# A change to a kernel

A Trainium2 kernel in raw Bass for eight cores. Each change is traced through the code before it is run; then its result is given, and at the end why.

## The inputs

From the reference program:

~~~python
D_MODEL = 2048
BATCH = 4
SEQ = 2048
DEPTH = 2
D_MIX = D_MODEL
D_BRANCH = D_MIX // 4
RWKV_HEAD = 64
RWKV_HEADS = D_BRANCH // RWKV_HEAD
RWKV_LORA_W = 64
RWKV_LORA_A = 64
RWKV_GN_EPS = 64e-5
ATT_HEAD = 64
ATT_Q_HEADS = D_BRANCH // ATT_HEAD
ATT_KV_HEADS = 2
ATT_GROUP = ATT_Q_HEADS // ATT_KV_HEADS
WINDOW = 128
ATT_BLOCK = WINDOW
NEG_INF = -1e30
POOL_WINDOWS = (2, 4, 8, 16)
POOL_GROUPS = len(POOL_WINDOWS)
POOL_CH = D_BRANCH // POOL_GROUPS
SGU_CHUNK = 128
SGU_GROUPS = 4
SGU_CH = D_BRANCH // SGU_GROUPS
LN_EPS = 1e-5
NORM_EPS = 1e-6
A_COLS = 3 * D_BRANCH + RWKV_LORA_W + RWKV_LORA_A
B_COLS = D_BRANCH + 2 * ATT_KV_HEADS * ATT_HEAD
C_COLS = D_BRANCH
D_COLS = 2 * D_BRANCH
G_COLS = D_MIX
D_IN = A_COLS + B_COLS + C_COLS + D_COLS + G_COLS
SPLITS = (A_COLS, A_COLS + B_COLS, A_COLS + B_COLS + C_COLS, A_COLS + B_COLS + C_COLS + D_COLS)
def setup_inputs(seed: int = 0) -> dict:
    key = jax.random.key(seed)
    ks = jax.random.split(key, 24)
    L = DEPTH
    nrm = lambda k, shape, s: jax.random.normal(k, shape, jnp.float32) * s
    return {
        'x': nrm(ks[0], (BATCH, SEQ, D_MODEL), 1.0),
        'pre_norm_w': 1.0 + nrm(ks[1], (L, D_MODEL), 0.02),
        'post_norm_w': 1.0 + nrm(ks[2], (L, D_MODEL), 0.02),
        'w_in': nrm(ks[3], (L, D_MODEL, D_IN), D_MODEL ** -0.5),
        'shift_mu': jax.random.uniform(ks[4], (L, A_COLS), jnp.float32),
        'rwkv_w0': jax.random.uniform(ks[5], (L, D_BRANCH), jnp.float32, -4.0, 1.0),
        'rwkv_w_up': nrm(ks[6], (L, RWKV_LORA_W, D_BRANCH), 0.1),
        'rwkv_a0': nrm(ks[7], (L, D_BRANCH), 0.1),
        'rwkv_a_up': nrm(ks[8], (L, RWKV_LORA_A, D_BRANCH), 0.1),
        'rwkv_k_k': 0.85 + nrm(ks[9], (L, D_BRANCH), 0.02),
        'rwkv_k_a': 1.0 + nrm(ks[10], (L, D_BRANCH), 0.02),
        'rwkv_r_k': nrm(ks[11], (L, RWKV_HEADS, RWKV_HEAD), 0.1),
        'rwkv_ln_w': 1.0 + nrm(ks[12], (L, D_BRANCH), 0.02),
        'rwkv_ln_b': nrm(ks[13], (L, D_BRANCH), 0.02),
        'attn_sinks': nrm(ks[14], (L, ATT_Q_HEADS), 0.5),
        'pool_w': nrm(ks[15], (L, POOL_GROUPS, POOL_CH, POOL_CH), POOL_CH ** -0.5),
        'pool_scale': 1.0 + nrm(ks[16], (L, D_BRANCH), 0.02),
        'sgu_norm_w': 1.0 + nrm(ks[17], (L, D_BRANCH), 0.02),
        'sgu_w': nrm(ks[18], (L, SGU_GROUPS, SGU_CHUNK, SGU_CHUNK), 0.5 * SGU_CHUNK ** -0.5),
        'sgu_b': 1.0 + nrm(ks[19], (L, SGU_GROUPS, SGU_CHUNK), 0.02),
        'w_out': nrm(ks[20], (L, D_MIX, D_MODEL), D_MIX ** -0.5),
    }
~~~

## The kernel

This version passes the check below. Parts that the changes do not touch are left out, as marked.

~~~python
import contextlib
import numpy as np
import ml_dtypes
import concourse.bass as bass
import concourse.mybir as mybir
from concourse.bass_utils import run_bass_kernel_spmd
F32 = mybir.dt.float32
BF16 = mybir.dt.bfloat16
AF = mybir.ActivationFunctionType
ALU = mybir.AluOpType
AX = mybir.AxisListType
D = 2048
SEQ = 2048
TB = 512
C0 = -0.6065306597126334
GN_EPS = 64e-5
LN_EPS = 1e-5
NORM_EPS = 1e-6
L = 2
NEG = -1e30
UNITS = [("F", 0, 0), ("F", 1, 0), ("F", 2, 0), ("S", 0, 1), ("F", 3, 0), ("S", 1, 1), ("R", 2, 1), ("R", 3, 1)]
NU = len(UNITS)
ROWS = {0: (0, 1024), 1: (1024, 2048)}
def lay(u):
    return UNITS[u][2]
def full(u):
    return UNITS[u][0] != "S"
def unit(kinds, block, layer):
    return [u for u in range(NU) if UNITS[u][0] in kinds and UNITS[u][1:] == (block, layer)][0]
def beside_light(u):
# ... lines 31 to 36 stand in the diff
            return v
    return -1
NT = 72
# ... lines 40 to 63 left out
    GCOLS["O%d" % _i] = (256 * _i, 256)
GNAMES = list(GCOLS)
for _i in range(5):
# ... lines 67 to 73 stand in the diff
def window(w):
    s = [[] for _ in range(NT)]
    small = [[] for _ in range(NT)]
    def put(t, u, *stage):
        if ok(u) and (full(u) or stage[0] not in FULL_ONLY):
            (s if stage[0] in CHAIN else small)[t].append((stage[0], u) + stage[1:])
# ... lines 80 to 98 left out
    for p, u, t in ((2, w, 2), (3, w, 11), (0, w + 1, 48), (1, w + 1, 56)):
        put(t + (1 if w < 0 and p == 0 else 2 * (p == 0)), u, "lora", p)
        for i, at in enumerate((3, 4) if w >= 0 else (0, 0) if p else (1, 1)):
            put(t + at, u, "pa", p, i)
        for i, at in enumerate((5, 6, 7)):
            put(t + at, u, "pb", p, i)
        put(t + 8 + 2 * (w < 0 and p == 0), u, "pc", p)
    put(49 if w >= 0 else 48, w + 1, "lo")
# ... lines 107 to 125 stand in the diff
    elif light:
        pre = ((20, 23, 24, 25), (20, 24, 26, 27), (25 + gat, 28, 29, 30), (27 + gat, 30, 31, 32))
    else:
        pre = ((33, 36, 37, 38), (35, 38, 41, 42), (39 + 2 * gat, 41 + 2 * gat, 42 + 2 * gat, 43 + 2 * gat), (42 + gat, 44 + gat, 45 + gat, 46 + gat))
    for i, (a, b, c, d) in enumerate(pre):
        put(a, w + 1, "ldn", i)
        put(b, w + 1, "n1", i)
        put(c, w + 1, "n2", i)
# ... lines 134 to 156 left out
def dense(w):
    back, light = ok(w - 1) and full(w - 1), ok(w) and not full(w)
    gat = ok(w + 1) and UNITS[w + 1][0] == "R"
    r = lambda t: t if back else 0
    d = [(w, "A2a", 2, 0, 5), (w, "A2b", 1, 0, 9), (w - 1, "GA1", 2, 3, 5), (w, "A3a", 2, 10, 14), (w, "A3b", 1, 10, 18)]
    if w < NU:
        d += [(w - 1, "O%d" % i, 2, 6, 39 if light else 25) for i in range(8)]
    else:
# ... lines 165 to 172 stand in the diff
    return [x for x in d if ok(x[0])]
def parts(u, g, c):
    if full(u):
# ... lines 176 to 291 left out
    def put(name, v):
        cb[:, slice(*CB[name])] = v
# ... lines 294 to 330 left out
        self.sem = stack.enter_context(nc.semaphore("s_" + name))
        self.n = 0
        self.at = {}
    def hit(self, *step):
        self.n += self.by
        self.at[step] = self.n
        return self.sem, self.by
    def mark(self, *step):
        self.at[step] = self.n
# ... lines 340 to 343 left out
    def wait_ge(self, sig, *step):
        n = sig.at.get(step, 0)
        if n > self.past.get(sig.name, 0):
            self.e.wait_ge(sig.sem, n)
            self.past[sig.name] = n
# ... lines 349 to 357 left out
def build():
    nc = bass.Bass("TRN2", target_bir_lowering=False)
    stack = contextlib.ExitStack()
    def din(name, shape, dt=F32):
        return nc.dram_tensor(name, list(shape), dt, kind="ExternalInput").ap()
    x_d = din("x", [SEQ, D])
# ... lines 364 to 366 left out
    postw_d = din("post_norm_w", [L, D])
# ... lines 368 to 381 left out
    out_d = nc.dram_tensor("out", [1024, D], F32, kind="ExternalOutput").ap()
    wsc = nc.dram_tensor("wsc", [L, len(GNAMES), 128, 16 * 256], BF16).ap()
    xs_d = [nc.dram_tensor("xs%d" % i, [1024, D], F32).ap() for i in range(2)]
    def sb(name, shape, dt=F32, stk=stack):
        return stk.enter_context(nc.sbuf_tensor("s_" + name, list(shape), dt))
    hT = [sb("hT%d" % i, [128, 16, TB], BF16) for i in range(2)]
    yT = sb("yT", [128, 16, TB], BF16)
    wbuf = [sb("wbuf%d" % i, [128, 16 * 256], BF16) for i in range(NW)]
# ... lines 390 to 396 stand in the diff
    nhalf = sb("nhalf", [128, 8])
    sk = sb("sk", [128, L * 8])
# ... lines 399 to 409 left out
    pw = sb("pw", [128, D])
    nsm = sb("nsm", [128, 8, 4])
# ... lines 412 to 419 left out
    bv = [sb("bv%d" % p, [128, TB], BF16) for p in range(4)]
# ... lines 421 to 426 left out
    LR = [sb("LR%d" % i, [128, 2, 2, 256], BF16) for i in range(2)]
# ... lines 428 to 448 left out
    with contextlib.ExitStack() as st:
        xt = [sb("xt%d" % i, [128, D], F32, st) for i in range(2)]
    tr, tk_, tv, tw, tcs, tav, te = [sb("t_" + n, [128, TB]) for n in ("r", "k", "v", "w", "cs", "av", "e")]
    rkp = sb("rkp", [128, TB], BF16)
    sq = sb("sq", [128, TB], BF16)
# ... lines 454 to 470 left out
    S0, S1, S2, PA, PB = PS[0:5]
    PR = PS[5:8]
# ... lines 473 to 481 stand in the diff
    def pc(u, off, n=1):
        l = lay(u)
        return pcol[:, l * NPC + off: l * NPC + off + n]
    def dc(u, off, n=1):
        l = lay(u)
        return dcol[:, l * NDC + off: l * NDC + off + n]
    SIGS = []
    def sig(name, by=1):
        s = Sig(nc, stack, name, by)
        SIGS.append(s)
        return s
    p_ch, a_ch, v_ch = sig("pe_chunk"), sig("act_chunk"), sig("dve_chunk")
    p_ln, a_ln, v_ln, g_ln = sig("pe_lane"), sig("act_lane"), sig("dve_lane"), sig("pool_lane")
    p_pr, a_pr, v_pr = sig("pe_prep"), sig("act_prep"), sig("dve_prep")
    p_at, a_at, v_at, g_at = sig("pe_att"), sig("act_att"), sig("dve_att"), sig("pool_att")
    p_nm, a_nm, v_nm, g_nm = sig("pe_norm"), sig("act_norm"), sig("dve_norm"), sig("pool_norm")
    p_pl, a_pl, v_pl, g_pl = sig("pe_pool"), sig("act_pool"), sig("dve_pool"), sig("pool_pool")
    p_sg, v_sg, g_sg = sig("pe_sgu"), sig("dve_sgu"), sig("pool_sgu")
    v_set, g_set = sig("dve_set"), sig("pool_set")
    d_cb, d_cst, d_wl, d_stg = sig("dma_bf16_const", 16), sig("dma_const", 16), sig("dma_lora", 16), sig("dma_stage", 16)
# ... lines 502 to 513 stand in the diff
    def wait_bank(q, *user):
        if LASTUSE[user] is None:
            return
# ... lines 517 to 522 stand in the diff
        elif k == "LW":
            q.wait_ge(a_pr, *a, "sgw")
        elif k == "LA":
            q.wait_ge(a_pr, *a, "av")
        elif k == "SS":
            q.wait_ge(v_pr, *a, "bmax")
        elif k == "BO":
            q.wait_ge(v_pr, *a, "bv")
# ... lines 531 to 538 left out
        elif k == "NT":
            q.wait_ge(a_nm, *a, "hT")
        elif k == "bd":
            q.wait_ge(a_pl, *a, "pd")
        elif k == "pm":
            q.wait_ge(v_pl, *a, "y")
        elif k == "sg":
            q.wait_ge(v_sg, *a, "s")
# ... lines 547 to 555 stand in the diff
        W = GCOLS[g][1]
        wt = wbuf[j % NW][:, 0:16 * W].rearrange("p (k n) -> p k n", k=16)
        if part == 0:
            q.wait_ge(d_cast[j % NW], j)
            q.wait_ge(d_w[j % NW], j)
            if g[0] in "OP":
                q.wait_ge(v_ch, u, "GA1", 1)
# ... lines 563 to 565 left out
        P = bank("ch", u, g, c)
# ... lines 567 to 580 left out
        elif g[0] in "OPCV":
            src = yT if g[0] in "OP" else h
# ... lines 583 to 618 left out
    def pe_lane(q, kind, u, g, k=0):
# ... lines 620 to 626 left out
        if kind == "ltrb":
            q.wait_ge(v_pr, u, pr[1], "B")
            for e_, P in ((0, PA), (1, PB)):
# ... lines 630 to 634 left out
                rows = slice(e_ * 64, (e_ + 1) * 64)
# ... lines 636 to 728 left out
    def pe_att(q, kind, u, i, g=0, e_=0):
# ... lines 730 to 732 left out
        if kind == "S":
# ... lines 734 to 742 left out
            P = bank("S", u, i, g, e_)
# ... lines 744 to 757 left out
        elif kind == "T":
            q.wait_ge(a_at, u, i, g, 1, "x")
            wait_bank(q, "T", u, i, g)
            P = bank("T", u, i, g)[:, :].bitcast(BF16)
# ... lines 762 to 767 left out
        elif kind == "V":
# ... lines 769 to 771 left out
            P = bank("V", u, i)
# ... lines 773 to 783 left out
        elif kind == "OT":
            q.wait_ge(v_at, u, i, "ot")
            wait_bank(q, "OT", u, i)
            P = bank("OT", u, i)[:, :].bitcast(BF16)
# ... lines 788 to 790 left out
    def pe_norm(q, u, i):
        q.wait_ge(v_nm, u, i, "xn")
        xb = xin(u, i).bitcast(BF16)
        for h in range(2):
            wait_bank(q, "NT", u, i, h)
            P = bank("NT", u, i, h)[:, :].bitcast(BF16)
# ... lines 797 to 800 left out
    def pe_pool(q, kind, u, g):
        e, l = q.e, lay(u)
        if kind == "bd":
            q.wait_ge(a_ch, u, "C1", 1)
            wait_bank(q, "bd", u, g)
            P = bank("bd", u, g)
# ... lines 807 to 863 left out
    def act_chunk(q, u, g, c):
        e, par = q.e, u % 2
        P = bank("ch", u, g, c)
# ... lines 867 to 877 left out
        elif g[0] == "A" or (g, c) == ("X0", 0):
            ci, dst = shift_of(g, c)
# ... lines 880 to 901 left out
        elif g[0] == "C":
            q.wait_ge(v_nm, before(u), 1, "o3")
            h0 = int(g[1]) * 256
            e.copy(out=ztok[:, 2 * c:2 * c + 2, h0:h0 + 256], in_=P[:, :].rearrange("p (a n) -> p a n", a=2)).then_inc(*a_ch.hit(u, g, c))
        elif g[0] == "V":
            q.wait_ge(v_nm, before(u), 3, "o3")
            h0 = int(g[1]) * 256
            e.activation(out=vraw[:, 2 * c:2 * c + 2, h0:h0 + 256], in_=P[:, :].rearrange("p (a n) -> p a n", a=2), func=AF.Gelu).then_inc(*a_ch.hit(u, g, c))
        elif g[0] == "U":
            q.wait_ge(v_nm, before(u), 3, "o3")
            e.activation(out=ug[2 * int(g[1]) + c][:, :], in_=P[:, :], func=AF.Gelu).then_inc(*a_ch.hit(u, g, c))
        elif g[0] == "G":
            n = GN[u, g, c]
# ... lines 915 to 927 stand in the diff
        e = q.e
        if kind == "lo":
            q.wait_ge(v_ch, u, "X0", 0)
            q.wait_ge(p_pr, u - 1, 3, "w")
            e.activation(out=lora_t[0:64, :], in_=tr[0:64, :], func=AF.Tanh).then_inc(*a_pr.hit(u, "lora"))
# ... lines 933 to 961 left out
    def act_lane(q, kind, u, g, k=0):
# ... lines 963 to 980 left out
    def act_att(q, kind, u, i, g=0, e_=0):
        e = q.e
        alone = first(u) and i == 0
        if kind == "S":
            P = bank("S", u, i, g, e_)
# ... lines 986 to 989 left out
            for cc in range(2):
                h = 4 * g + 2 * cc + e_
                c0 = 128 if alone else 0
                ins = e.activation(out=Pt[e_][:, cc, c0:256], in_=P[:, cc * 256 + c0:(cc + 1) * 256], func=AF.Exp, bias=nm[i % 2][:, h:h + 1],
                                   accum_out=sm[i % 2][:, h:h + 1])
# ... lines 995 to 1007 left out
        elif kind == "OT":
            q.wait_ge(p_at, u, i, "OT")
            wait_yT(q, u)
            e.copy(out=yT[:, 4:8, i * 128:(i + 1) * 128], in_=bank("OT", u, i)[:, :].bitcast(BF16)[:, 0:512].rearrange("p (c t) -> p c t", c=4))\
                .then_inc(*a_at.hit(u, i, "y"))
    def act_norm(q, kind, u, i):
# ... lines 1014 to 1031 stand in the diff
            else:
                junk = hT[u % 2][:, :, i * 128:(i + 1) * 128]
            e.activation(out=junk, in_=src.rearrange("p (k t) -> p k t", k=16), func=AF.Square, scale=float(D) ** -0.5,
                         accum_out=nsm[:, n, 0:1]).then_inc(*a_nm.hit(u, i, kind))
        elif kind == "n3":
            for h in range(2):
                q.wait_ge(p_nm, u, i, h)
                q.wait_ge(a_nm, u, i, "n1")
# ... lines 1040 to 1082 left out
    def dve_chunk(q, u, g, c):
        e, l = q.e, lay(u)
        P = bank("ch", u, g, c)
# ... lines 1086 to 1089 left out
        elif g[0] == "A" or (g, c) == ("X0", 0):
            ci, dst = shift_of(g, c)
            out = dst
            q.wait_ge(a_ch, u, g, c)
# ... lines 1094 to 1097 left out
            mu0 = dc(u, MUF + ci) if u and full(u) and not full(before(u, layer=True)) else pc(u, MU + ci)
            e.scalar_tensor_tensor(out=out[:, 0:1], in0=carry[:, l, ci:ci + 1], scalar=mu0, in1=dst[:, 0:1], op0=ALU.mult, op1=ALU.add)\
                .then_inc(*v_ch.hit(u, g, c, "c0"))
# ... lines 1101 to 1106 stand in the diff
            k = "ABCD".index(g[1]) * 4 + h
            q.wait_ge(a_ch, u, g, c)
            if g[1] == "A":
                q.wait_ge(v_ln, (u, 3 + 4 * int(g[2])), "yt")
                wait_yT(q, u)
                e.scalar_tensor_tensor(out=yT[:, k, :], in0=bv[h][:, :], scalar=pc(u, LNB + h), in1=sgt[n % 2][:, :], op0=ALU.add, op1=ALU.mult)\
                    .then_inc(*v_ch.hit(u, g, c))
# ... lines 1114 to 1121 left out
    def dve_prep(q, kind, u, p=0, half=0):
        e = q.e
        if kind == "lo":
            q.wait_ge(v_ch, u, "X0", 0)
            q.wait_ge(p_pr, u - 1, 3, "a")
            e.tensor_copy(out=lora_t[64:128, :], in_=tr[64:128, :]).then_inc(*v_pr.hit(u, "lora"))
            return
        pp = prevP(u, p)
        if kind == "pa" and half == 0:
            q.wait_ge(a_pr, u, p, "sgw")
# ... lines 1132 to 1138 stand in the diff
            e.tensor_tensor(out=te[:, :].rearrange("p (c t) -> p c t", c=4), in0=tcs[:, :].rearrange("p (c t) -> p c t", c=4),
                            in1=tcs[:, 63:512:128].unsqueeze(2).to_broadcast([128, 4, 128]), op=ALU.subtract).then_inc(*v_pr.hit(u, p, "cc"))
            q.wait_ge(v_pr, u, p, "cc")
            e.scalar_tensor_tensor(out=tw[:, :], in0=te[:, :], scalar=-1.0, in1=tw[:, :], op0=ALU.add, op1=ALU.subtract).then_inc(*v_pr.hit(u, p, "pw"))
            q.wait_ge(a_pr, u, p, "rho")
            q.wait_ge(v_ln, (u - 1, 4 * (p // 2) + 2), "H")
            e.tensor_tensor(out=srho[:, p, 0:3], in0=sC[:, p, 0:3], in1=rho[:, p, 1:4], op=ALU.mult).then_inc(*v_pr.hit(u, p, "srho"))
# ... lines 1146 to 1183 left out
    def dve_lane(q, kind, u, g, k=0):
# ... lines 1185 to 1191 left out
        if kind == "ltrb":
            q.wait_ge(v_pr, u, pr[1], "beta")
            q.wait_ge(p_ln, prevG(*M), "Y")
            for e_, P in ((0, PA), (1, PB)):
                q.wait_ge(p_ln, G, "ltrb", e_)
                for pi in range(2):
                    ins = e.scalar_tensor_tensor(out=LR[b][:, e_, pi, 0:nt], in0=P[:, pi * 256:pi * 256 + nt], scalar=beta[:, pr[pi], ch, e_:e_ + 1], in1=m2,
# ... lines 1199 to 1210 left out
        elif kind == "hb":
# ... lines 1212 to 1215 left out
            for pi in range(2):
                if u and full(u) and not full(before(u, layer=True)):
                    ins = e.tensor_scalar(out=Hb[b][:, pi, :], in0=Hc[:, l, pr[pi], :], scalar1=rho[:, pr[pi], 0:1], scalar2=flag[:, 0:1], op0=ALU.mult, op1=ALU.mult)
                else:
                    ins = e.tensor_scalar(out=Hb[b][:, pi, :], in0=Hc[:, l, pr[pi], :], scalar1=rho[:, pr[pi], 0:1], scalar2=None, op0=ALU.mult)
# ... lines 1221 to 1232 left out
        elif kind == "post":
# ... lines 1234 to 1237 left out
            for pi in range(2):
                p = pr[pi]
                src = S2[:, 256 + pi * 128:256 + (pi + 1) * 128]
                if ch < 3:
                    ins = e.scalar_tensor_tensor(out=Hb[1 - b][:, pi, :], in0=src, scalar=srho[:, p, ch:ch + 1], in1=C_("bd"), op0=ALU.mult, op1=ALU.mult)
                else:
                    ins = e.scalar_tensor_tensor(out=Hc[:, l, p, :], in0=src, scalar=sC[:, p, 3:4], in1=C_("bd"), op0=ALU.mult, op1=ALU.mult)
            ins.then_inc(*v_ln.hit(G, "H"))
        elif kind == "gn1":
# ... lines 1247 to 1249 left out
            for hh in range(4):
                ins = e.bn_stats(out=st6[:, hh, :], in_=PB[:, hh * 64:(hh + 1) * 64])
            ins.then_inc(*v_ln.hit(G, "st"))
            q.wait_ge(v_ln, G, "st")
            for hh in range(4):
                ins = e.bn_aggr(out=mv[:, hh, :], in_=st6[:, hh, :])
# ... lines 1256 to 1259 left out
        elif kind == "gn2":
# ... lines 1261 to 1263 left out
            for hh in range(4):
                ins = e.tensor_scalar(out=yh[:, hh * 64:(hh + 1) * 64], in0=PB[:, hh * 64:(hh + 1) * 64], scalar1=mv[:, hh, 0:1], scalar2=grs[:, hh:hh + 1],
                                      op0=ALU.subtract, op1=ALU.mult)
            ins.then_inc(*v_ln.hit(G, "yn"))
        elif kind == "yt":
            q.wait_ge(p_ln, G, "yt")
            q.wait_ge(v_pr, u, pr[1], "bv")
            for pi in range(2):
                p = pr[pi]
                ins = e.scalar_tensor_tensor(out=bv[p][:, csl], in0=PA[:, :].bitcast(BF16)[:, pi * 128:(pi + 1) * 128], scalar=pc(u, LNW + p), in1=bv[p][:, csl],
                                             op0=ALU.mult, op1=ALU.add)
            ins.then_inc(*v_ln.hit(G, "yt"))
    def dve_att(q, kind, u, i, g=0, e_=0):
        e, l = q.e, lay(u)
        alone = first(u) and i == 0
        n_, s_ = nm[i % 2], sm[i % 2]
# ... lines 1280 to 1288 left out
        elif kind == "V":
            q.wait_ge(v_at, u, i, 1, 1, "nm")
            q.wait_ge(v_at, *((u, i - 1, "den") if i else (before(u), 3, "den")))
            e.tensor_tensor(out=es[:, :], in0=sk[:, l * 8:l * 8 + 8], in1=n_[:, :], op=ALU.add).then_inc(*v_at.hit(u, i, "sa"))
            q.wait_ge(a_at, u, i, "es")
            e.tensor_tensor(out=den[:, :], in0=s_[:, :], in1=es[:, :], op=ALU.add).then_inc(*v_at.hit(u, i, "den"))
            q.wait_ge(v_at, u, i, "den")
            e.reciprocal(out=den[:, :], in_=den[:, :]).then_inc(*v_at.hit(u, i, "rden"))
            q.wait_ge(v_at, u, i, "rden")
            q.wait_ge(p_at, u, i, "V")
            q.wait_ge(p_at, *((u, i - 1, "OT") if i else (before(u), 3, "OT")))
# ... lines 1300 to 1311 stand in the diff
            q.wait_ge(g_nm, u, i, "n1")
            q.wait_ge(d_pw, u, "pre")
            q.wait_ge(a_nm, u, i, "n1")
            e.scalar_tensor_tensor(out=xin(u, i).bitcast(BF16)[:, 0:D], in0=xin(u, i), scalar=nsm[:, i, 3:4], in1=pw[:, :], op0=ALU.mult, op1=ALU.mult)\
                .then_inc(*v_nm.hit(u, i, "xn"))
        elif kind == "o2":
            q.wait_ge(g_nm, u, i, "o1")
            q.wait_ge(d_pw, u, "post")
            e.scalar_tensor_tensor(out=o[:, i, :], in0=o[:, i, :], scalar=nsm[:, 4 + i, 3:4], in1=pw[:, :], op0=ALU.mult, op1=ALU.mult)\
# ... lines 1321 to 1329 stand in the diff
        q.wait_ge(g_set, "state")
        for st in STAGES:
# ... lines 1332 to 1342 left out
                dve_prep(q, kind, *a)
            elif kind in ("ltrb", "akrk", "tk", "hb", "sv", "post", "gn1", "gn2", "yt"):
# ... lines 1345 to 1351 stand in the diff
                q.wait_ge(p_pl, u, g, "pm")
                wait_yT(q, u)
                e.tensor_scalar(out=yT[:, 8 + g, :], in0=bank("pm", u, g)[:, :], scalar1=pc(u, PSC + g), scalar2=None, op0=ALU.mult).then_inc(*v_pl.hit(u, g, "y"))
            elif kind == "dn" and a[2] == 0:
                u, i = a[:2]
                q.wait_ge(a_ch, u, "V1", i // 2)
                q.wait_ge(v_sg, *((u, i - 1, "mv") if i else (before(u), 3, "vn")))
                e.bn_stats(out=dst6[:, :], in_=vraw[:, i, :]).then_inc(*v_sg.hit(u, i, "st"))
# ... lines 1360 to 1376 left out
                e.scalar_tensor_tensor(out=sT[:, :].rearrange("p (i t) -> p i t", i=4), in0=bank("sg", u, g)[:, :].rearrange("p (i t) -> p i t", i=4),
                                       scalar=pc(u, SNW + g), in1=brep[:, g:g + 1, :].to_broadcast([128, 4, 128]), op0=ALU.mult, op1=ALU.add)\
# ... lines 1379 to 1383 left out
    def pool_cast(q, j):
# ... lines 1385 to 1390 left out
        if j >= NW:
            q.wait_ge(p_ch, *JL[j - NW], LASTC[JL[j - NW]])
            q.wait_ge(d_scr[j % NW], j - NW)
        c0, W = GCOLS[g]
        src = (wout_d if g[0] == "O" else win_d)[l, :, 16 * c0:16 * (c0 + W)]
        q.e.dma_start(out=wbuf[j % NW][:, 0:16 * W], in_=src).then_inc(*d_cast[j % NW].hit(j))
    def pool_prog(q):
        e = q.e
# ... lines 1399 to 1405 stand in the diff
            kind, a = st[0], st[1:]
            if kind == "ch":
# ... lines 1408 to 1410 left out
            elif kind in ("n1", "o1"):
                u, i = a
                n = i if kind == "n1" else 4 + i
                q.wait_ge(v_nm, u, i, kind)
# ... lines 1415 to 1425 stand in the diff
                q.wait_ge(v_ln, G, "ve")
                q.wait_ge(v_ln, M if M[0] < 0 or full(M[0]) else (before(G[0]), 7), "yn")
                e.tensor_tensor(out=grs[:, :], in0=gve[:, :], in1=nhalf[:, 0:4], op=ALU.pow).then_inc(*g_ln.hit(G, "rs"))
            elif kind == "dn" and a[2] == 0:
                u, i = a[:2]
                q.wait_ge(v_sg, u, i, "ve")
                q.wait_ge(v_sg, before(u), i, "vn")
                e.tensor_tensor(out=drs[:, i:i + 1], in0=dve_[:, i:i + 1], in1=nhalf[:, 0:1], op=ALU.pow).then_inc(*g_sg.hit(u, i))
# ... lines 1434 to 1438 left out
                e.tensor_copy(out=kprev[:, l, :, :], in_=kcur[u % 2][:, :, 384:512]).then_inc(*g_at.hit(u, "kp"))
            elif kind == "zp":
                u, l = a[0], lay(a[0])
                q.wait_ge(p_pl, u, 3, "bd")
                q.wait_ge(a_ch, u, "C1", 1)
                e.tensor_copy(out=zprev[:, l, :], in_=ztok[:, 3, :]).then_inc(*g_pl.hit(u, "zp"))
            elif kind == "o3" and a[0] == NU - 1:
                store_tile(q, *a)
            elif kind in ("ldo", "ldn"):
                u, i = a
                if UNITS[u][0] == "R":
# ... lines 1450 to 1459 stand in the diff
        u, g = JL[j]
        l = lay(u)
# ... lines 1462 to 1464 left out
        W = GCOLS[g][1]
        q.wait_ge(p_ch, *JL[j - NW], LASTC[JL[j - NW]])
        q.wait_ge(d_scr[j % NW], j - NW)
        q.wait_ge(d_scr[f % NW], f)
        q.e.dma_start(out=wbuf[j % NW][:, 0:16 * W], in_=wsc[l, GNAMES.index(weights(g)), :, 0:16 * W]).then_inc(*d_w[j % NW].hit(j))
# ... lines 1470 to 1509 stand in the diff
                d_cst.mark("all")
                e.dma_start(out=pw[:], in_=prew_d[0:1, :].partition_broadcast(128)).then_inc(*d_pw.hit(0, "pre"))
# ... lines 1512 to 1523 left out
        e.dma_start(out=triu[:], in_=tril_d[:, :]).then_inc(*d_stg.hit())
        d_stg.mark("all")
# ... lines 1526 to 1532 stand in the diff
        for st in STAGES:
            kind, a = st[0], st[1:]
            if kind == "ch":
                u, g, c = a
                l, j = lay(u), J[u, g]
                if j == 0 and c == FIRSTC[u, g]:
                    sp_stage(q)
                if c == FIRSTC[u, g] and KEPT[l, weights(g)] == j:
                    W = GCOLS[g][1]
                    q.wait_ge(d_cast[j % NW], j)
                    e.dma_start(out=wsc[l, GNAMES.index(g), :, 0:16 * W], in_=wbuf[j % NW][:, 0:16 * W]).then_inc(*d_scr[j % NW].hit(j))
                if c == LASTC[u, g]:
                    sp_load(q, j + NW)
# ... lines 1546 to 1560 stand in the diff
                    b = UNITS[u][1]
# ... lines 1562 to 1570 stand in the diff
                u, l = a[0], lay(a[0])
                q.wait_ge(v_sg, before(u), 3, "s")
                e.dma_start(out=brep[:].rearrange("p g i -> p (g i)"), in_=sgub_d[l:l + 1, :].partition_broadcast(128)).then_inc(*d_br.hit(u))
# ... lines 1574 to 1576 left out
                elif not full(before(u, layer=True)):
                    q.wait_ge(v_nm, before(u), 3, "o3")
                    q.wait_ge(v_sg, before(u), 3, "y")
# ... lines 1580 to 1587 stand in the diff
        prog(Queue(Dry()))
    for s in SIGS:
        s.n = 0
# ... lines 1591 to 1657 left out
~~~

## The check

Each version is built for the chip and then run in the instruction-level simulator with its race detector on. The run must end, and the outputs must be finite and agree with the reference within bounds. A version can fail by a data race, a semaphore race, a deadlock, NaN or inf, wrong values, a read of memory that it has not written, or a refusal by the build. The simulator fills memory that was never written with NaN and refuses most reads of bytes that still belong to an earlier tile.

## Change 1, to the kernel above

~~~diff
--- before.py
+++ after.py
@@ -31,6 +31,8 @@
     return u >= 0 and u + 1 < NU and not full(u + 1)
 def first(u):
     return u == 0
+def folded(u):
+    return u >= 0 and full(u) and not beside_light(u)
 def before(u, par=False, layer=False):
     for v in range(u - 1, -1, -1):
         if (lay(v) == lay(u)) if layer else (full(v) and (not par or (u - v) % 2 == 0)):
@@ -67,7 +69,7 @@
     GCOLS["P%d" % _i] = GCOLS["O%d" % _i]
 def weights(g):
     return "O" + g[1] if g[0] == "P" else g
-FULL_ONLY = ("gn1", "gn2", "yt", "ldo", "o1", "o2", "o3", "S", "T", "V", "OT", "kp", "bd", "pm", "dn", "sg", "zp")
+FULL_ONLY = ("gn1", "gn2", "yt", "ldo", "ldp", "o1", "o2", "os", "o3", "S", "T", "V", "OT", "kp", "bd", "pm", "dn", "sg", "zp")
 CHAIN = ("hb", "z0", "sv", "post")
 def ok(u):
     return 0 <= u < NU
@@ -107,19 +109,28 @@
     back, light = ok(w - 1) and full(w - 1), ok(w) and not full(w)
     gat = ok(w - 1) and UNITS[w - 1][0] == "R"
     if w == NU:
-        post = ((None, 14, 15, 16), (None, 16, 17, 18), (None, 27, 28, 29), (None, 28, 29, 30))
+        post = ((None, 14), (None, 15), (None, 27), (None, 28))
     elif light:
         post = ((33, 40, 41, 42), (33, 42, 43, 44), (44, 44, 45, 46), (46, 46, 47, 48))
     else:
-        post = ((20, 26, 27, 28), (20, 28, 29, 30), (29 + 2 * gat, 30, 31, 32 + gat), (31 + 2 * gat, 32, 33, 34 + gat))
-    for i, (a, b, c, d) in enumerate(post):
+        post = ((20, 27), (20, 28), (25, 29 + gat), (25, 30 + gat))
+    for i, at in enumerate(post):
         if w < NU:
-            put(a, w - 1, "ldo", i)
+            put(at[0], w - 1, "ldo", i)
         if w == NU - 1:
             put(36 + i, w, "ldo", i)
-        put(b, w - 1, "o1", i)
-        put(c, w - 1, "o2", i)
-        put(d, w - 1, "o3", i)
+        if folded(w - 1):
+            if w == NU and i in (0, 2):
+                put(at[1] - 1, w - 1, "os", i, i + 2)
+            elif w < NU and i == 0:
+                put(26, w - 1, "os", 0, 4)
+            put(at[1], w - 1, "o3", i)
+        elif back:
+            put(at[1], w - 1, "o1", i)
+            put(at[2], w - 1, "o2", i)
+            put(at[3], w - 1, "o3", i)
+    if ok(w) and folded(w):
+        put(36 if w == NU - 1 else 66, w, "ldp")
     gat = ok(w + 1) and UNITS[w + 1][0] == "R"
     if w < 0:
         pre = ((33, 34, 35, 37), (33, 36, 37, 39), (33, 38, 39, 41), (33, 40, 41, 43))
@@ -165,8 +176,8 @@
         d += [(w - 1, "O%d" % i, (0,), 6, 12) for i in range(8)]
         d += [(w - 1, g, (1,), 13, 25) for g in ("O5", "O6", "O7", "P0", "P1", "P2", "P3", "P4")]
     d += [(w, "X1", 2, 0, 25)] * first(w)
-    d += [(w, "Q0", 2, r(26), 29), (w, "Q1", 2, r(26), 30), (w, "C0", 2, r(31), 34), (w, "C1", 2, r(31), 35), (w, "V0", 2, r(35), 40), (w, "V1", 2, r(35), 42),
-          (w, "U0", 2, r(35), 47), (w, "U1", 2, r(35), 49)]
+    d += [(w, "Q0", 2, r(26), 29), (w, "Q1", 2, r(26), 30), (w, "C0", 2, r(29), 34), (w, "C1", 2, r(29), 35), (w, "V0", 2, r(31), 40), (w, "V1", 2, r(31), 42),
+          (w, "U0", 2, r(31), 47), (w, "U1", 2, r(31), 49)]
     d += [(w + 1, "X0", 2, 33 if light else 47 + gat, 48), (w + 1, "A0a", 2, 50, 52), (w + 1, "A0b", 1, 50, 55), (w + 1, "A1a", 2, 57 if w < 0 else 56, 60), (w + 1, "A1b", 1, 57 if w < 0 else 56, 63)]
     d += [(w, "GA0", 2, 39, 71), (w, "GC0", 2, 45, 71), (w, "GC1", 2, 45, 71), (w + 1, "X1", 2, 33 if light else 48, 71)][:4 if w >= 0 else 3]
     d += [(w, g, 2, 57, 71) for g in ("GD0", "GD1")] + [(w, g, 2, 66, 71) for g in ("GB0", "GB1")]
@@ -390,7 +401,8 @@
     cb = sb("cb", [128, NCB], BF16)
     pcol = sb("pcol", [128, L * NPC])
     dcol = sb("dcol", [128, L * NDC])
-    ones = sb("ones", [128, 128])
+    one = sb("one", [128, 1])
+    ssq = sb("ssq", [128, 4, 8])
     flag = sb("flag", [128, 1])
     idx = sb("idx", [128, 4], mybir.dt.uint32)
     distF = sb("distF", [128, 256], BF16)
@@ -473,9 +485,9 @@
     def xin(u, i):
         return o[:, i, :] if u == 0 and i >= 2 else xt[i % 2][:, :]
     def xres(u, i):
-        if u == NU - 1 and i >= 2:
-            return hT[(u + 1) % 2][:, 8 * (i % 2):8 * (i % 2) + 8, :].rearrange("p k t -> p (k t)").bitcast(F32)
-        return yT[:, 8 * (i % 2):8 * (i % 2) + 8, :].rearrange("p k t -> p (k t)").bitcast(F32) if beside_light(u) else xt[i % 2][:, :]
+        if i < 2 and not beside_light(u):
+            return xt[i][:, :]
+        return (hT[(u + 1) % 2] if u == NU - 1 else yT)[:, 8 * (i % 2):8 * (i % 2) + 8, :].rearrange("p k t -> p (k t)").bitcast(F32)
     def C_(name, a=0, b=None):
         lo, hi = CB[name]
         return cb[:, lo + a:(hi if b is None else lo + b)]
@@ -502,12 +514,10 @@
     d_w = [sig("dma_w%d" % i, 16) for i in range(NW)]
     d_cast = [sig("dma_cast%d" % i, 16) for i in range(NW)]
     d_scr = [sig("dma_scratch%d" % i, 16) for i in range(NW)]
-    d_x = [sig("dma_x%d" % i, 16) for i in range(2)]
-    d_xs = [sig("dma_first_x%d" % i, 16) for i in range(2)]
-    d_gx = [sig("dma_gather%d" % i, 16) for i in range(2)]
+    d_x = [sig("dma_x%d" % i, 16) for i in range(4)]
+    d_gx = [sig("dma_gather%d" % i, 16) for i in range(4)]
     d_end = sig("dma_last_out", 16)
-    d_gl = [sig("dma_last_x%d" % i, 16) for i in range(2)]
-    d_o = [sig("dma_out%d" % i, 16) for i in range(2)]
+    d_o = [sig("dma_out%d" % i, 16) for i in range(4)]
     d_pw, d_br, d_fb = sig("dma_normw", 16), sig("dma_sgub", 16), sig("dma_bfirst", 16)
     def bank(*user):
         return PR[BANK[user]]
@@ -517,6 +527,9 @@
         k, a = LASTUSE[user][0], LASTUSE[user][1:]
         if k == "ch":
             if a[1][0] == "A" or a[1:] == ("X0", 0):
+                q.wait_ge(v_ch, *a)
+            elif a[1][0] in "OP" and folded(a[0]):
+                q.wait_ge(a_ch, *a)
                 q.wait_ge(v_ch, *a)
             else:
                 q.wait_ge(a_ch, *a)
@@ -547,9 +560,14 @@
     def wait_yT(q, u):
         v = before(u)
         q.wait_ge(p_ch, v, "O7", 1)
-        if beside_light(v):
-            for i in (2, 3):
-                q.wait_ge(d_o[i % 2], v, i)
+        for i in range(0 if beside_light(v) else 2, 4):
+            q.wait_ge(d_o[i], v, i)
+    def o_free(q, u):
+        q.wait_ge(p_at, u, 3, "OT")
+        q.wait_ge(p_pl, u, 3, "pm")
+        q.wait_ge(g_pl, u, "zp")
+        q.wait_ge(p_sg, u, 3)
+        q.wait_ge(v_sg, u, 3, "y")
     def pe_chunk(q, u, g, c, part, of):
         e = q.e
         j = J[u, g]
@@ -915,13 +933,17 @@
             if n >= 2:
                 q.wait_ge(v_ch, *GATES[n - 2])
             e.activation(out=sgt[n % 2][:, :], in_=P[:, :], func=AF.Silu).then_inc(*a_ch.hit(u, g, c))
+        elif folded(u):
+            n = int(g[1])
+            q.wait_ge(v_nm, before(u), 0, "os")
+            for t in (2 * c, 2 * c + 1):
+                h0 = (t - 2 * c) * 256
+                ins = e.activation(out=hT[u % 2][:, 2 * n:2 * n + 2, t * 128:(t + 1) * 128], in_=P[:, h0:h0 + 256].rearrange("p (k t) -> p k t", k=2), func=AF.Square,
+                                   scale=float(D) ** -0.5, accum_out=ssq[:, t, n:n + 1])
+            ins.then_inc(*a_ch.hit(u, g, c))
         else:
             if (g, c) == ("O0", 0):
-                q.wait_ge(p_at, u, 3, "OT")
-                q.wait_ge(p_pl, u, 3, "pm")
-                q.wait_ge(g_pl, u, "zp")
-                q.wait_ge(p_sg, u, 3)
-                q.wait_ge(v_sg, u, 3, "y")
+                o_free(q, u)
             h0 = int(g[1]) * 256
             e.copy(out=o[:, 2 * c:2 * c + 2, h0:h0 + 256], in_=P[:, :].rearrange("p (a n) -> p a n", a=2)).then_inc(*a_ch.hit(u, g, c))
     def act_prep(q, kind, u, p=0, half=0):
@@ -1014,18 +1036,19 @@
         e = q.e
         if kind in ("n1", "o1"):
             if kind == "n1":
-                q.wait_ge(d_xs[i % 2] if u == 0 and i >= 2 else d_x[i % 2], u, i, "n")
-                q.wait_ge(d_gx[i % 2], u, i, "n")
+                q.wait_ge(d_x[i], u, i, "n")
+                q.wait_ge(d_gx[i], u, i, "n")
                 if u > 1:
                     q.wait_ge(p_ch, *LASTIN[u - 2])
                 src = xin(u, i)
                 n = i
             else:
-                q.wait_ge(a_ch, u, *(("O7", 1) if u < NU - 1 else ("O7", 0) if i < 2 else ("P4", 1)))
+                q.wait_ge(a_ch, u, "O7", 1)
                 src = o[:, i, :]
                 n = 4 + i
             q.wait_ge(v_nm, u - 1 if kind == "n1" else before(u), i, kind)
-            if kind == "o1" and beside_light(u):
+            if kind == "o1":
+                q.wait_ge(v_nm, before(u), 0, "os")
                 q.wait_ge(a_nm, u, i - 1, "o1")
                 q.wait_ge(p_at, u, 3, 1, 1, "S")
                 junk = qTb[:, :, :].rearrange("p c (k t) -> p (c k) t", k=4)
@@ -1101,6 +1124,14 @@
             e.scalar_tensor_tensor(out=out[:, 1:TB], in0=P[:, 0:TB - 1], scalar=pc(u, MU + ci), in1=dst[:, 1:TB], op0=ALU.mult, op1=ALU.add)
             q.wait_ge(v_ch, u, g, c, "c0")
             e.tensor_copy(out=carry[:, l, ci:ci + 1], in_=P[:, TB - 1:TB]).then_inc(*v_ch.hit(u, g, c))
+        elif g[0] in "OP" and folded(u):
+            if (g, c) == ("O0", 0):
+                o_free(q, u)
+            q.wait_ge(p_ch, u, g, c)
+            q.wait_ge(d_pw, u, "post")
+            h0 = int(g[1]) * 256
+            e.tensor_tensor(out=o[:, 2 * c:2 * c + 2, h0:h0 + 256], in0=P[:, :].rearrange("p (a n) -> p a n", a=2), in1=pw[:, h0:h0 + 256].unsqueeze(1).to_broadcast([128, 2, 256]),
+                            op=ALU.mult).then_inc(*v_ch.hit(u, g, c))
         elif g[0] == "G":
             n = GN[u, g, c]
             h = int(g[2]) * 2 + c
@@ -1132,7 +1163,7 @@
             q.wait_ge(v_pr, pp[0], pp[1], "B")
             for ch in range(4):
                 s_ = slice(ch * 128, (ch + 1) * 128)
-                ins = e.tensor_tensor_scan(out=tcs[:, s_], data0=ones[:, :], data1=tw[:, s_], initial=0.0, op0=ALU.add, op1=ALU.add)
+                ins = e.tensor_tensor_scan(out=tcs[:, s_], data0=one[:, 0:1].to_broadcast([128, 128]), data1=tw[:, s_], initial=0.0, op0=ALU.add, op1=ALU.add)
             ins.then_inc(*v_pr.hit(u, p, "cs"))
         elif kind == "pa":
             q.wait_ge(v_pr, u, p, "cs")
@@ -1300,12 +1331,20 @@
             q.wait_ge(v_nm, before(u), 0, "o3")
             e.tensor_tensor(out=ot[:, :].rearrange("p (h c) -> p h c", h=8), in0=bank("V", u, i)[:, :].rearrange("p (h c) -> p h c", h=8),
                             in1=den[:, :].unsqueeze(2).to_broadcast([128, 8, 64]), op=ALU.mult).then_inc(*v_at.hit(u, i, "ot"))
-    def dve_norm(q, kind, u, i):
+    def dve_norm(q, kind, u, i, j=0):
         e = q.e
+        if kind == "os":
+            q.wait_ge(a_ch, u, *(("O7", 1) if u < NU - 1 else ("O7", 0) if i < 2 else ("P4", 1)))
+            v = before(u)
+            q.wait_ge(g_nm, *((u, 0, "os") if i else (v, 0, "os") if folded(v) else (v, 3, "o1")))
+            e.tensor_reduce(out=nsm[:, 4 + i:4 + j, 0], in_=ssq[:, i:j, :], axis=AX.X, op=ALU.add).then_inc(*v_nm.hit(u, i, "ss"))
+            q.wait_ge(v_nm, u, i, "ss")
+            e.tensor_scalar(out=nsm[:, 4 + i:4 + j, 2], in0=nsm[:, 4 + i:4 + j, 0], scalar1=NORM_EPS, scalar2=None, op0=ALU.add).then_inc(*v_nm.hit(u, i, "os"))
+            return
         if kind in ("n1", "o1"):
             n = i if kind == "n1" else 4 + i
             q.wait_ge(a_nm, u, i, kind)
-            q.wait_ge(g_nm, u - 1 if kind == "n1" else before(u), i, kind)
+            q.wait_ge(g_nm, u - 1 if kind == "n1" else before(u), i if kind == "n1" or not folded(before(u)) else 0, kind if kind == "n1" or not folded(before(u)) else "os")
             e.tensor_scalar(out=nsm[:, n, 2:3], in0=nsm[:, n, 0:1], scalar1=NORM_EPS, scalar2=None, op0=ALU.add)\
                 .then_inc(*v_nm.hit(u, i, kind))
         elif kind == "n2":
@@ -1321,9 +1360,13 @@
                 .then_inc(*v_nm.hit(u, i, "o2"))
         elif kind == "o3":
             q.wait_ge(v_nm, u, i, "o2")
-            q.wait_ge(d_x[i % 2], u, i, "o")
-            q.wait_ge(d_gl[i % 2] if u == NU - 1 and i >= 2 else d_gx[i % 2], u, i, "o")
-            e.tensor_tensor(out=xres(u, i), in0=xres(u, i), in1=o[:, i, :], op=ALU.add).then_inc(*v_nm.hit(u, i, "o3"))
+            q.wait_ge(d_x[i], u, i, "o")
+            q.wait_ge(d_gx[i], u, i, "o")
+            if folded(u):
+                q.wait_ge(g_nm, u, i - i % 2 if u == NU - 1 else 0, "os")
+                e.scalar_tensor_tensor(out=xres(u, i), in0=o[:, i, :], scalar=nsm[:, 4 + i, 3:4], in1=xres(u, i), op0=ALU.mult, op1=ALU.add).then_inc(*v_nm.hit(u, i, "o3"))
+            else:
+                e.tensor_tensor(out=xres(u, i), in0=xres(u, i), in1=o[:, i, :], op=ALU.add).then_inc(*v_nm.hit(u, i, "o3"))
     def dve_prog(q):
         e = q.e
         dve_set(q)
@@ -1345,7 +1388,7 @@
                 dve_lane(q, kind, *a)
             elif kind in ("S", "V"):
                 dve_att(q, kind, *a)
-            elif kind in ("n1", "n2", "o1", "o2", "o3"):
+            elif kind in ("n1", "n2", "o1", "o2", "os", "o3"):
                 dve_norm(q, kind, *a)
             elif kind == "pm":
                 u, g = a
@@ -1399,7 +1442,7 @@
         e.memset(nhalf[:], -0.5)
         for tl in (Hc, carry, kprev, vprev):
             e.memset(tl[:], 0.0)
-        e.memset(ones[:], 1.0)
+        e.memset(one[:], 1.0)
         e.memset(zprev[:], 0.0).then_inc(*g_set.hit("state"))
         q.wait_ge(g_set, "state")
         for st in STAGES:
@@ -1415,11 +1458,17 @@
                 if kind == "n1":
                     q.wait_ge(v_nm, u - 1, i, "xn")
                 else:
-                    q.wait_ge(v_nm, before(u), i, "o2")
+                    q.wait_ge(v_nm, before(u), *((3, "o3") if folded(before(u)) else (i, "o2")))
                 e.tensor_tensor(out=nsm[:, n, 3:4], in0=nsm[:, n, 2:3], in1=nhalf[:, 0:1], op=ALU.pow).then_inc(*g_nm.hit(u, i, kind))
                 if st == ("n1", 0, 1):
                     for j in range(NW):
                         pool_cast(q, j)
+            elif kind == "os":
+                u, i, j = a
+                q.wait_ge(v_nm, u, i, "os")
+                v = before(u)
+                q.wait_ge(v_nm, v, 3, "o3")
+                e.tensor_tensor(out=nsm[:, 4 + i:4 + j, 3], in0=nsm[:, 4 + i:4 + j, 2], in1=nhalf[:, 0:j - i], op=ALU.pow).then_inc(*g_nm.hit(u, i, "os"))
             elif kind == "gn1":
                 G = a
                 M = prevG(*G)
@@ -1450,10 +1499,10 @@
                     x_wait(q, kind, u, i)
                     r0 = UNITS[u][1] - 2
                     for v in (unit("F", r0, 0), unit("F", r0 + 2, 0)):
-                        q.wait_ge(d_o[i % 2], v, i)
+                        q.wait_ge(d_o[i], v, i)
                     q.wait_ge(d_cst, "all")
                     e.indirect_dma_start(out=xres(u, i) if kind == "ldo" else xin(u, i), out_offset=None, in_=xs_d[r0][:, :], in_offset=bass.IndirectOffsetOnAxis(ap=idx[:, i:i + 1], axis=0))\
-                        .then_inc(*(d_gl if u == NU - 1 and kind == "ldo" and i >= 2 else d_gx)[i % 2].hit(u, i, kind[2]))
+                        .then_inc(*d_gx[i].hit(u, i, kind[2]))
     def sp_load(q, j):
         if j >= len(JL):
             return
@@ -1470,40 +1519,35 @@
     def rows(d, r, i):
         return d[r * TB + i * 128:r * TB + (i + 1) * 128, :]
     def x_wait(q, kind, u, i):
-        if kind == "ldo" and u == NU - 1 and i < 2:
-            q.wait_ge(d_o[i % 2], u - 1, i + 2)
-            q.wait_ge(p_pr, u, 3, "bo")
-            q.wait_ge(a_pr, u, 3, "sq")
-            q.wait_ge(v_pr, u, 3, "bv")
+        if kind == "ldo" and i < 2 and not beside_light(u):
+            v = u if u == NU - 1 else u + 1
+            if u == NU - 1:
+                q.wait_ge(d_o[i], u - 1, i)
+            else:
+                q.wait_ge(p_nm, v, 3, 1)
+            q.wait_ge(p_pr, v, 3, "bo")
+            q.wait_ge(a_pr, v, 3, "sq")
+            q.wait_ge(v_pr, v, 3, "bv")
         elif kind == "ldo" and u == NU - 1:
             q.wait_ge(p_ch, *LASTIN[u - 1])
-            q.wait_ge(a_nm, u - 1, 3, "o1")
-        elif kind == "ldo" and beside_light(u):
-            if i < 2:
+            q.wait_ge(v_nm, u - 1, 0, "os")
+        elif kind == "ldo":
+            if i >= 2 and beside_light(u):
+                q.wait_ge(d_o[i - 2], u, i - 2)
+            else:
                 q.wait_ge(p_ch, u, "O7", 1)
-            else:
-                q.wait_ge(d_o[i % 2], u, i - 2)
-        elif kind == "ldo":
-            if i < 2:
-                q.wait_ge(p_pr, u + 1, 3, "bo")
-                q.wait_ge(a_pr, u + 1, 3, "sq")
-                q.wait_ge(v_pr, u + 1, 3, "bv")
-                q.wait_ge(p_nm, u + 1, 3, 1)
-            else:
-                q.wait_ge(d_o[i % 2], u, i - 2)
+        elif i < 2:
+            if not beside_light(u - 2):
+                q.wait_ge(d_o[i], u - 2, i)
+            q.wait_ge(v_pr, u - 1, 3, "bv")
+            q.wait_ge(p_pr, u - 1, 3, "bo")
+            q.wait_ge(p_nm, u - 1, 3, 1)
         else:
-            if i < 2:
-                if not beside_light(u - 2):
-                    q.wait_ge(d_o[i % 2], u - 2, i + 2)
-                q.wait_ge(v_pr, u - 1, 3, "bv")
-                q.wait_ge(p_pr, u - 1, 3, "bo")
-                q.wait_ge(p_nm, u - 1, 3, 1)
-            else:
-                q.wait_ge(p_nm, u, i - 2, 1)
+            q.wait_ge(p_nm, u, i - 2, 1)
     def sp_first(q):
         e = q.e
         for i in range(4):
-            e.dma_start(out=xin(0, i), in_=rows(x_d, 0, i)).then_inc(*(d_x if i < 2 else d_xs)[i % 2].hit(0, i, "n"))
+            e.dma_start(out=xin(0, i), in_=rows(x_d, 0, i)).then_inc(*d_x[i].hit(0, i, "n"))
             if i == 0:
                 for tl, src in ((pcol, pcol_d[:, :]), (sk, sink_d[0:1, :].partition_broadcast(128)), (flag, flag_d[:, :]), (idx, idx_d[:, :]), (distF, distF_d[:, :])):
                     e.dma_start(out=tl[:], in_=src).then_inc(*d_cst.hit())
@@ -1526,7 +1570,7 @@
     def store_tile(q, u, i):
         q.wait_ge(v_nm, u, i, "o3")
         b = UNITS[u][1]
-        q.e.dma_start(out=rows(out_d, b - 2, i) if lay(u) else rows(xs_d[b % 2], b // 2, i), in_=xres(u, i)).then_inc(*(d_end if u == NU - 1 else d_o[i % 2]).hit(u, i))
+        q.e.dma_start(out=rows(out_d, b - 2, i) if lay(u) else rows(xs_d[b % 2], b // 2, i), in_=xres(u, i)).then_inc(*(d_end if u == NU - 1 else d_o[i]).hit(u, i))
     def sp_prog(q):
         e = q.e
         sp_first(q)
@@ -1546,15 +1590,14 @@
             elif kind in ("ldo", "ldn") and st[:2] != ("ldn", 0):
                 u, i = a
                 l = lay(u)
-                if i == 0 and kind == "ldo":
-                    q.wait_ge(v_nm, u + 2 if beside_light(u) else u + 1, 3, "xn")
-                    q.wait_ge(v_nm, before(u), 3, "o2")
+                if i == 0 and kind == "ldo" and beside_light(u):
+                    q.wait_ge(v_nm, u + 2, 3, "xn")
                     e.dma_start(out=pw[:], in_=postw_d[l:l + 1, :].partition_broadcast(128)).then_inc(*d_pw.hit(u, "post"))
-                elif i == 0:
-                    q.wait_ge(v_nm, u - 3, 3, "o2")
+                elif i == 0 and kind == "ldn":
+                    q.wait_ge(v_nm, u - 1, 3, "xn")
                     if full(u - 1):
-                        q.wait_ge(v_nm, u - 2, 3, "o2")
-                    q.wait_ge(v_nm, u - 1, 3, "xn")
+                        v = u - 2 if full(u - 2) else u - 3
+                        q.wait_ge(*((v_ch, v, "O7", 1) if folded(v) else (v_nm, v, 3, "o2")))
                     e.dma_start(out=pw[:], in_=prew_d[l:l + 1, :].partition_broadcast(128)).then_inc(*d_pw.hit(u, "pre"))
                 if UNITS[u][0] != "R":
                     x_wait(q, kind, u, i)
@@ -1562,9 +1605,18 @@
                     src = rows(x_d, b, i)
                     if l:
                         src = rows(xs_d[b % 2], b // 2, i)
-                        q.wait_ge(d_o[i % 2], unit("F", b, 0), i)
+                        q.wait_ge(d_o[i], unit("F", b, 0), i)
                     dst = xres(u, i) if kind == "ldo" else xin(u, i)
-                    e.dma_start(out=dst, in_=src).then_inc(*d_x[i % 2].hit(u, i, kind[2]))
+                    e.dma_start(out=dst, in_=src).then_inc(*d_x[i].hit(u, i, kind[2]))
+            elif kind == "ldp":
+                u, l = a[0], lay(a[0])
+                q.wait_ge(v_nm, u + 1 if u < NU - 1 else u, 3, "xn")
+                v = before(u)
+                if u == NU - 1:
+                    q.wait_ge(v_ch, v, "O7", 1)
+                elif v >= 0 and beside_light(v):
+                    q.wait_ge(v_nm, v, 3, "o2")
+                e.dma_start(out=pw[:], in_=postw_d[l:l + 1, :].partition_broadcast(128)).then_inc(*d_pw.hit(u, "post"))
             elif kind == "o3" and a[0] < NU - 1:
                 store_tile(q, *a)
             elif kind == "z0" and a[1] == 0 and full(a[0]):
@@ -1580,8 +1632,8 @@
                     e.dma_start(out=sT[:, :], in_=fbF_d[:, 0:1024].bitcast(F32)).then_inc(*d_fb.hit(u, "hi"))
                     q.wait_ge(d_fb, u, "hi")
                     e.dma_start(out=fbprev[:, :], in_=fbF_d[:, 1024:1536]).then_inc(*d_fb.hit(u))
-        for i in range(2):
-            q.wait_ge(d_o[i], NU - 2, 2 + i)
+        for i in range(4):
+            q.wait_ge(d_o[i], NU - 2, i)
         q.wait_ge(d_end, NU - 1, 3)
     progs = [pe_prog, act_prog, dve_prog, pool_prog, sp_prog]
     for prog in progs:
~~~

### Trace

1. Hunks in order.
- `folded(u)` added. `FULL_ONLY` gains "ldp" and "os".
- `post` slots reshaped. "os" replaces o1/o2 for folded units, and "ldp" is placed at 66 or 36.
- `dense`: the C, V and U ranges start earlier.
- SBUF: `ones` becomes `one`; `ssq` [128,4,8] is new.
- `xres`: tiles 2 and 3 always sit in yT (hT for unit 7).
- `d_x`, `d_gx` and `d_o` become four each; `d_xs` and `d_gl` go.
- `wait_bank` waits on ACT and DVE for folded O/P. `wait_yT` is widened. `o_free` is factored out.
- ACT O/P: Square of PSUM into hT, with accumulation into `ssq`. DVE O/P: PSUM times `pw` into `o`.
- Scan operand is broadcast. DVE "os", o3 fused; Pool "os".
- SP: pw loads, `x_wait`, stores, final waits.

2. Which units are folded? UNITS 3 and 5 are "S", so `beside_light` holds for 2 and 4. Folded units are 0, 1, 6 and 7. `before` gives 1→0, 2→1, 4→2, 6→4, 7→6. o1/o2 remain only for 2 and 4, so removing `beside_light(u)` from the o1 junk test changes nothing there.

3. Space: 512 bytes per partition leave with `ones`; 4 + 128 arrive. No growth. `nhalf` has 8 columns, enough for `0:j-i` of 4. The reduce takes [128,4,8] to [128,4].

4. Can the Square junk overwrite h while it is read? It writes `hT[u % 2][:, 2n:2n+2, t*128:...]`, disjoint over n = 0..7 and t = 0..3. The last reader of h in unit u is GA1 (slots 3 to 5), and O part 0 waits `v_ch, u, "GA1", 1`, so PE has finished GA1 first. The next writer is n1 of u+2. Its tile 0 load waits `d_o[i], u - 2, i`, the store follows o3, o3 follows Pool "os", and that follows `a_ch` O7. Units 2 and 3 are covered through 0 and 1. For unit 7, xres in hT[0] waits `v_nm, u - 1, 0, "os"`. Ordered.

5. `ssq` reuse: ACT waits `v_nm, before(u), 0, "os"`. Unit 1 gets (0,0,"os"), unit 7 gets (6,0,"os"). For unit 6 the key (4,0,"os") does not exist, so the wait is void. ACT had already waited (1,0,"os") in o1 of unit 2, so the old read is behind it.

6. `nsm` columns: DVE "os" waits `g_nm` of (0,0) for unit 1, (4,3,"o1") for unit 6, (6,0) and then (7,0) for unit 7. Pool "os" waits o3 of the previous full unit. DVE o1 of unit 2 waits (1,0,"os"), Pool o1 waits (1,3,"o3"). Each rewrite has its reader behind it. Unit 7's first "os" needs c = 0 of all eight groups, and `("O7", 0)` is the last of those.

7. pw sequence: pre 1; post 0 after xn(1,3); O of unit 0; pre 2 after `v_ch, 0, "O7", 1`; post 1; O of unit 1; pre 3 after `v_ch, 1, "O7", 1`; pre 4 after xn(3); post 2 after xn(4); pre 5 after o2(2,3); pre 6; post 4; pre 7 after o2(4,3); post 6 after xn(7,3); post 7 after `v_ch, 6, "O7", 1`. No reader is overtaken, and `d_pw` increments stay one at a time.

8. yT as residual: tiles 2 and 3 load after `p_ch, u, "O7", 1`. The next unit's writers call `wait_yT`, which waits `d_o[2]` and `d_o[3]` (all four beside a light unit). The printed writers (OT, pm, GA) call it; the SGU writer is in left-out lines.

9. Do the four-way semaphores mix increments? `d_x[2]`: (1,2,"n") then (0,2,"o"): SP waited xn(1,3) in ldp. Then (2,2,"n"): SP stored (0,2) after o3. These hold. `d_gx[2]`: (6,2,"n") = 16, (7,2,"n") = 32, (6,2,"o") = 48, (7,2,"o") = 64. Before the last, Pool waits `p_ch` LASTIN[6], "os" of 6, and through tiles 0 and 1 `d_o[0]`, `d_o[1]` of unit 6. None of these follows o3(6,2) at slot 30. Only a Pool "gn1" wait on DVE in slots 31 to 37 would order it, and the lane slots are left out. Lanes number eight per 72 slots, so one is likely there. Open, not shown to fail.

10. Pool's ldo(6,2) at slot 25 waits `p_ch` O7 while O may run to 25. A cycle would need Pool work between the two in the order; the order inside a slot is left out.

11. The PSUM bank of a folded O chunk: who reads it, and in what order? ACT reads `P[:, h0:h0 + 256]` twice with Square; its printed branch waits only `v_nm` "os", with the PE wait in the left-out head. DVE does `q.wait_ge(p_ch, u, g, c)`, then `in0=P[:, :]` over all 128 partitions and 512 fp32, one whole 2 KiB bank. It does not wait `a_ch, u, g, c`. ACT does not wait `v_ch` of this chunk. `wait_bank` holds only the next PE writer, for both.

12. Unit 0, O0, c = 0: PE finishes and `p_ch` rises. ACT and DVE are both released by that one increment (DVE also by `d_pw`, loaded in the previous window, and `o_free`). Both stream the same bank in all four quadrants. A middle chunk, O4 c = 1, and unit 7's P4 c = 1 do the same. Compare the shift branch on A chunks: there DVE does `q.wait_ge(a_ch, u, g, c)` before reading P, so the two readers are serial.

13. Is read against read harmless? The Trainium skill's PSUM page says no two engines may be in one bank and quadrant at once, reads against reads included, and names ScalarE read with VectorE read as measured to raise the collision and return wrong data. Does any other wait order the pair? The "os" wait on ACT concerns the previous unit, and `o_free` on DVE concerns `p_at`, `p_pl`, `g_pl`, `p_sg` and `v_sg`, none from this chunk. The left-out head of `dve_chunk` precedes another branch of the same `elif` chain. Nothing printed orders them.

14. Weighing: hT junk, `ssq`, `nsm`, pw and yT close. The `d_gx[2]` reuse in window 7 is possible only, and late. The same-bank reads of ACT and DVE start at unit 0's first O chunk in window 1, far earlier, and recur on every folded chunk. The expected first failure is the PSUM bank conflict; the remaining doubt is whether the detector reports two reads.

Verdict before the run: it fails with a data race (chance of passing: 40 in 100).

### Result

The version failed with a data race.

~~~text
PsumBankConflict: PSUM bank conflict (core 0): DVE READ(ps7) and the earlier Activation READ(ps7) both use PSUM bank 7, partitions 0-31, and nothing orders them: the earlier instruction is Activation instruction #273 and engine DVE is only synchronized with Activation instructions through #269.
Prior Instruction I-22074 : ACT Activation out=[dt.bfloat16@s_hT0_set:[[8192, 128], [512, 2], [1, 128]], dt.float32@s_ssq_set:[[32, 128], [1, 1]]] in=[dt.float32@ps7_set:[[512, 128], [1, 256]], 0, 0.02209708691207961, 0] func=ActivationFunctionType.Square 
Current Instruction I-26233 : DVE TensorTensor out=[dt.float32@s_o_set:[[8192, 128], [2048, 2], [1, 256]]] in=[dt.float32@ps7_set:[[512, 128], [1, 512]], dt.float32@s_pw_set:[[2048, 128], [0, 2], [1, 256]]] op=AluOpType.mult  update:S[s_dve_chunk]++1
~~~

## Trying a fix

Steps 11 to 13 found this: Activation #273, the Square of a folded chunk, and the DVE TensorTensor into `o` both read ps7, bank 7. DVE is synchronized only through Activation #269, because its new branch waits `p_ch` and not `a_ch`. That wait is what the repair has to supply.

~~~diff
--- before.py
+++ after.py
@@ -1128,5 +1128,5 @@
             if (g, c) == ("O0", 0):
                 o_free(q, u)
-            q.wait_ge(p_ch, u, g, c)
+            q.wait_ge(a_ch, u, g, c)
             q.wait_ge(d_pw, u, "post")
             h0 = int(g[1]) * 256
~~~

`a_ch` rises on the second Square of the chunk, so DVE starts only when both ACT reads are done, as in the shift branch; ACT stands behind PE there. ACT waits for nothing later from DVE, so a cycle is unlikely, and no space changes. The wait also covers every O and P chunk of units 0, 1, 6 and 7. The doubt left is the `d_gx[2]` reuse of step 9 and the left-out slot order. Chance of passing: 77 in 100.

The patched version passed the check.

The run confirms the cure: the two reads of each folded chunk are now ordered, and nothing behind them fails the check; the patched version was not run on a chip. It gives up the overlap of the two reads within one chunk. The reverse order, with ACT waiting for the chunk's `v_ch` before its Squares, was another place. The forecast's "ACT stands behind PE there" rests on the left-out head of `act_chunk`.

## Why change 1 failed

Two engines may not be in one PSUM bank and quadrant at once, read against read included: the Trainium skill's PSUM page states it. Before the change ACT's `e.copy` was the only printed reader of these chunks, so no order between two readers was needed.

A chip would be harmed when the streams overlap: the page measured ScalarE read with VectorE read raising `PSUM_COLLISION` and returning wrong data. This kernel on a chip: not run.

The trace in hindsight. The forecast before the first run was right, and steps 11 to 13 decided it. The result settles step 14's doubt, "whether the detector reports two reads": it does. Step 13 saw only the printed part of `dve_chunk`; the message confirms that nothing there orders the pair. Step 9's open `d_gx[2]` reuse rested on unseen lane slots ("one is likely"); the patched version keeps those lines and passes, so the simulator finds no fault there, which says nothing of a chip. Step 9's "Only" was too strong: the `dn` branch of `pool_prog` also waits on DVE, through `v_sg`, and its slots are left out too. Step 10's possible cycle likewise did not appear in the patched version. Step 8 left the SGU writer to left-out lines.

To carry over. When a change adds a second engine's access, even a read, to a PSUM bank and quadrant, check that some chain of waits orders one access after the other's completion, in either order, because a shared wait on the matmul leaves two reads of one bank and quadrant unordered.
